# A change to a kernel

A Trainium2 kernel in raw Bass. Each change is traced through the code before it is run; then its result is given, and at the end why.

## The inputs

From the reference program:

~~~python
D_MODEL = 1024
BATCH = 1
SEQ = 1024
DEPTH = 1
N_MIXERS = 3
RMS_EPS = 1e-6
BLOCK = 128
NEG = -1e30
SWA_HEAD_DIM = 64
SWA_HEADS = D_MODEL // SWA_HEAD_DIM
SWA_KV_HEADS = SWA_HEADS // 8
SWA_GROUP = SWA_HEADS // SWA_KV_HEADS
WINDOW = 128
SB_HEAD_DIM = 64
SB_HEADS = D_MODEL // SB_HEAD_DIM
RET_QK_DIM = 256
RET_HEADS = D_MODEL // RET_QK_DIM
RET_V_DIM = 2 * RET_QK_DIM
D_FF = 4 * D_MODEL
N_A = len(range(0, DEPTH, N_MIXERS))
N_B = len(range(1, DEPTH, N_MIXERS))
N_C = len(range(2, DEPTH, N_MIXERS))
GRID_W = 64
CTX_LEN = 256
MLA_HEADS = 8
QK_NOPE = 64
QK_ROPE = 32
QK_DIM = QK_NOPE + QK_ROPE
V_DIM = 64
Q_LORA = 384
KV_LORA = 256
ROPE_THETA = 10000.0
Q_BLOCK = 128
F_GROUPS = 4
F_GROUP_DIM = 128
D_F = F_GROUPS * F_GROUP_DIM
OFF_Q = 0
OFF_KV = OFF_Q + Q_LORA
OFF_KPE = OFF_KV + KV_LORA
OFF_F = OFF_KPE + QK_ROPE
OFF_GA = OFF_F + D_F
OFF_GB = OFF_GA + D_MODEL
N_IN = OFF_GB + D_MODEL
N_EXPERTS = 16
D_EXPERT = 512
CAPACITY_FACTOR = 2
EPS = 1e-6
def setup_inputs(seed=0):
    out = dict(first_inputs(seed))
    for name, value in second_inputs(seed + 1).items():
        if name != "x":
            out[name + "_2"] = value
    return out
def setup_inputs(seed=0):
    import zlib
    import numpy as np
    out = dict(_drawn_inputs(seed))
    spreads = {}
    factors = {'attn_norm': 5.4,
     'mlp_norm': 3.021,
     'final_norm': 2.885,
     'swa_sinks': 2.858,
     'ctx_2': 8.0,
     'c_ctx_2': 8.0,
     'b_mod_2': 4.457,
     'norm1_g_2': 8.0,
     'q_a_norm_g_2': 8.0,
     'kv_a_norm_g_2': 8.0,
     'w_q_up_2': 4.603,
     'q_norm_g_2': 8.0,
     'k_norm_g_2': 8.0,
     'norm2_g_2': 8.0}
    for name, (base, spread) in spreads.items():
        noise = np.random.default_rng([zlib.crc32(name.encode()), seed]).standard_normal(out[name].shape)
        drawn = base * np.exp(spread * noise) if base else spread * noise
        out[name] = __import__('jax').numpy.asarray(drawn.astype(out[name].dtype))
    for name, factor in factors.items():
        out[name] = (out[name] * factor).astype(out[name].dtype)
    return out
~~~

## The kernel

This version passes the check below. Parts that the changes do not touch are left out, as marked.

~~~python
from contextlib import ExitStack
import numpy as np
import concourse.bass as bass
from concourse import mybir
F32 = mybir.dt.float32
F32R = mybir.dt.float32r
U32 = mybir.dt.uint32
ALU = mybir.AluOpType
ACT = mybir.ActivationFunctionType
AX = mybir.AxisListType
P = 128
T = 1024
TC = 256
TA = T + TC
EPS = 1e-6
KB = 1024
MLA_SCALE = 96.0 ** -0.5
O_CONST = 0
O_RING = 7 * KB
N_RAW, N_HL = 3, 4
O_HL = O_RING + N_RAW * 4 * KB
O_X = O_HL + N_HL * 8 * KB
O_U = O_X + 32 * KB
O_V = O_U + 64 * KB
ARENA = O_V + 60 * KB
class Eng:
    def __init__(self, e):
        self.e, self.met = e, {}
    def wait_ge(self, sem, value):
        if self.met.get(id(sem), 0) < value:
            self.met[id(sem)] = value
            self.e.wait_ge(sem, value)
class Steps:
    def __init__(self, sem):
        self.sem, self.value, self.taken = sem, {}, 0
    def plan(self, *steps):
        for s in steps:
            assert s not in self.value, s
            self.value[s] = len(self.value) + 1
# ... lines 40 to 43 left out
    def one(self, *step):
        self.taken += 1
        assert self.value[step] == self.taken, (step, self.value[step], self.taken)
        return self.sem, 1
class Loads:
    def __init__(self, sem):
        self.sem = sem
    def at(self, n):
        return self.sem, 16 * n
class Stage:
    def __init__(self, sem, name, pool=True):
        self.pe, self.act, self.dve = (Steps(sem(f"{name}_{e}")) for e in ("products", "act", "dve"))
        self.pool = Steps(sem(f"{name}_pool")) if pool else None
def build(nc, A, out):
    ctx = ExitStack()
    with ctx:
        _program(nc, A, out, ctx)
# ... lines 61 to 66 left out
def _program(nc, A, out, ctx):
    def sem(name):
        return ctx.enter_context(nc.semaphore(name))
    base = (nc.sbuf_base + 31) // 32 * 32
    ctx.enter_context(nc.sbuf_tensor("arena", [P, ARENA // 4], F32))
    psum = ctx.enter_context(nc.psum_tensor("psum", [P, 8, 512], F32))
    def at(name, shape, off, dt=F32):
        return nc.alloc_sbuf_tensor_at(name, [P] + list(shape), dt, offset=base + off)
    def pair(name, shape, off_hi, off_lo):
        return at(name + "_hi", shape, off_hi, F32R), at(name + "_lo", shape, off_lo, F32R)
    def bank(b, lo=0, hi=512):
        return psum[:, b, lo:hi]
    def two(b, c0=0, c1=1024):
        return psum[:, b:b + 2, :].rearrange("p b n -> p (b n)")[:, c0:c1]
    def half(i):
        return slice(512 * i, 512 * i + 512)
    ident = at("ident", [128], O_CONST)
    ones = at("ones", [128], O_CONST + 512)
    vec = at("vec", [128], O_CONST + 1024)
    mod = at("mod", [64], O_CONST + 1536)
    gq = at("gq", [96], O_CONST + 2048)
    gk = at("gk", [96], O_CONST + 2048 + 384)
    rope = at("rope", [8, 64], O_CONST + 3072)
    small = at("small", [128], O_CONST + 5120)
    st = at("st", [4, 16], O_CONST + 5632)
    modb = at("modb", [64], O_CONST + 5888)
    G1, G2, GF = vec[:, 0:8], vec[:, 8:16], vec[:, 16:24]
    N1, N2 = vec[:, 24:32], vec[:, 32:40]
    GQA, GKVA = vec[:, 40:43], vec[:, 43:45]
# ... lines 96 to 98 left out
    INV1024, INV384, INV256 = vec[:, 113:114], vec[:, 114:115], vec[:, 115:116]
# ... lines 100 to 105 left out
    def next_banks(n=1, but=()):
        b = turn[0]
        while b + n > 8 or set(but) & set(range(b, b + n)):
# ... lines 109 to 119 left out
    class Tile:
        def __init__(self, name, i, width, done):
            self.name, self.i, self.width, self.done = name, i, width, done
# ... lines 123 to 128 left out
    def tile(name, i, done, width=1024):
        tiles.append(Tile(name, i, width, done))
        return len(tiles) - 1
    def place_tiles(ring, first_ring, few, n_few):
        assert n_few % few == 0
        slot_last, place_last, count = {}, {}, {}
        for t, x in enumerate(tiles):
            x.slot = t % N_RAW if t < first_ring else ring[(t - first_ring) % len(ring)]
            x.place = t % few if t < n_few else (t - n_few) % N_HL
            x.raw_before, x.place_before = slot_last.get(x.slot), place_last.get(x.place)
            x.load = count[x.slot] = count.get(x.slot, 0) + 1
            slot_last[x.slot], place_last[x.place] = t, t
    def load_tile(sp, t):
# ... lines 142 to 144 left out
        for mark in (w_raw_free[x.slot] or ()) if x.load == 1 else ():
            sp.wait_ge(*mark)
        sp.e.dma_start(w_raw[x.slot][:, 0:x.width], A[x.name][x.i]).then_inc(w_in[x.slot].sem, 16)
    made = {"hi": 0, "lo": 0}
    resume_at = {}
    def make_hi(act, upto):
        while made["hi"] <= min(upto, len(tiles) - 1):
            x = tiles[made["hi"]]
            act.wait_ge(*w_in[x.slot].at(x.load))
# ... lines 154 to 157 left out
            act.e.activation(w_hl[x.place][0][:, 0:x.width], w_raw[x.slot][:, 0:x.width], ACT.Copy).then_inc(w_hi, 1)
            made["hi"] += 1
    def make_lo(dve, upto):
        while made["lo"] <= min(upto, len(tiles) - 1):
            x = tiles[made["lo"]]
            dve.wait_ge(w_hi, made["lo"] + 1)
            hi, lo = w_hl[x.place]
            dve.e.tensor_tensor(lo[:, 0:x.width], w_raw[x.slot][:, 0:x.width], f(hi[:, 0:x.width]),
                                ALU.subtract).then_inc(w_lo, 1)
            made["lo"] += 1
    def use(pe, t):
        pe.wait_ge(w_lo, t + 1)
        return w_hl[tiles[t].place]
    def cols(w, k, n):
        return w[0][:, k * n:(k + 1) * n], w[1][:, k * n:(k + 1) * n]
# ... lines 173 to 181 stand in the diff
        def plan_banks(self, but=()):
            self.b = next_banks(self.banks, but)
        def buf(self, k):
            return self.sq[1 + k % (len(self.sq) - 1) if k else 0][:, 0:self.w]
        def square(self, act, k, x, *marks):
            for mark in marks:
                act.wait_ge(*mark)
            before = k - (len(self.sq) - 1)
            if before > 0:
                act.wait_ge(*self.s.dve(self.name, "add", before))
            scale = 1.0 if self.scale is None else self.scale[:, k:k + 1]
            act.e.activation(self.buf(k), x, ACT.Square, scale=scale).then_inc(*self.s.act.one(self.name, "sq", k))
        def add(self, dve, k):
            dve.wait_ge(*self.s.act(self.name, "sq", k))
# ... lines 196 to 199 left out
        def sums(self, pe):
            claim(pe, self.b_sum)
            last = (self.s.dve(self.name, "add", self.n - 1) if self.n > 1 else self.s.act(self.name, "sq", 0))
            pe.wait_ge(*last)
            for tb in range(self.nb):
                m = pe.e.matmul(psum[:, self.b_sum, tb:tb + 1], self.sq[0][:, tb * P:(tb + 1) * P], self.inv,
                                start=tb == 0, stop=tb == self.nb - 1, skip_group_check=True)
            m.then_inc(*self.s.pe.one(self.name, "sum"))
            hand_over(self.b_sum, 1, self.s.act(self.name, "sd"))
        def root(self, act, *marks):
# ... lines 210 to 221 stand in the diff
            dve.e.tensor_tensor(dg[:, 0:self.nb, :], ident_rows(self.nb), by_block(r, self.nb),
                                ALU.mult).then_inc(*self.s.dve.one(self.name, "dg"))
        def rows(self, pe, dg):
            claim(pe, self.b, self.banks)
            pe.wait_ge(*self.s.dve(self.name, "dg"))
            for i in range(self.banks):
                w = min(4, self.nb - 4 * i)
                m = pe.e.matmul(psum[:, self.b + i, 0:w * P], ones[:],
                                dg[:, 4 * i:4 * i + w, :].rearrange("p a b -> p (a b)"), start=True, stop=True)
            m.then_inc(*self.s.pe.one(self.name, "row"))
        def row(self):
            return psum[:, self.b:self.b + self.banks, :].rearrange("p b n -> p (b n)")[:, 0:self.w]
        def plan_steps(self):
            self.s.act.plan(*[(self.name, "sq", k) for k in range(self.n)])
            self.s.dve.plan(*[(self.name, "add", k) for k in range(1, self.n)])
            self.plan_end()
        def plan_end(self):
            self.s.act.plan((self.name, "sd"))
            self.s.dve.plan((self.name, "rs"), (self.name, "dg"))
            self.s.pe.plan((self.name, "sum"), (self.name, "row"))
    class Apply:
        def __init__(self, name, nm, gain, src, dst, n=8, shift=None):
            self.name, self.nm, self.gain, self.src, self.dst, self.n, self.shift = name, nm, gain, src, dst, n, shift
            s = nm.s
            for k in range(n + 1):
                if k < n:
                    s.dve.plan((name, "t", k))
                if k and not self.of_pool(k - 1):
                    s.dve.plan((name, "lo", k - 1))
            s.act.plan(*[(name, "hi", k) for k in range(n)])
            if s.pool:
                s.pool.plan(*[(name, "lo", k) for k in range(n) if self.of_pool(k)])
        def of_pool(self, k):
            return self.shift is None and k % 3 == 1 and self.nm.s.pool is not None
        def done(self, k):
            return (self.nm.s.pool if self.of_pool(k) else self.nm.s.dve)(self.name, "lo", k)
        def tmp(self, k):
            return tmp[k % 2][:, 0:self.nm.w]
        def on_dve(self, dve, x_marks, *marks):
            s = self.nm.s
            dve.wait_ge(*s.pe(self.nm.name, "row"))
            for mark in marks:
                dve.wait_ge(*mark)
            for k in range(self.n + 1):
                if k < self.n:
# ... lines 267 to 270 left out
                    dve.e.scalar_tensor_tensor(self.tmp(k), self.src(k), self.gain[:, k:k + 1], self.nm.row(),
# ... lines 272 to 274 left out
        def lo(self, eng, k):
            s, (hi, lo) = self.nm.s, self.dst(k)
# ... lines 277 to 280 left out
        def on_act(self, act, *marks):
            s = self.nm.s
            for mark in marks:
                act.wait_ge(*mark)
            for k in range(self.n):
                act.wait_ge(*s.dve(self.name, "t", k))
                hi = self.dst(k)[0]
# ... lines 288 to 292 left out
        def on_pool(self, pool):
            for k in range(self.n):
                if self.of_pool(k):
                    self.lo(pool, k).then_inc(*self.nm.s.pool.one(self.name, "lo", k))
    X = at("X", [8, 1024], O_X)
    x_in = [Loads(sem(f"x_in{i}")) for i in range(4)]
    sq = [at(f"sq{i}", [1024], O_V + (48 + 4 * i) * KB) for i in range(3)]
    dg = at("dg", [8, P], O_V + 56 * KB)
# ... lines 301 to 304 left out
    R = [at(f"R{i}", [1024], O_X + (16 + 4 * i) * KB) for i in range(2)]
    si = Stage(sem, "in")
    nm1 = Norm("n1", si, 8, sq, INV1024)
    nm1.plan_banks()
    nm1.plan_steps()
    u1 = Apply("u", nm1, G1, lambda k: X[:, k, :], lambda k: ch(U, k))
# ... lines 311 to 316 left out
    def in_sp(sp):
        for i in range(4):
            sp.e.dma_start(X[:, 2 * i:2 * i + 2, :], A["xT"][:, 2 * i:2 * i + 2, :]).then_inc(x_in[i].sem, 16)
    def in_pool(pool):
        for dst, src in ((ident, "ident"), (ones, "ones"), (vec, "vec"), (gq, "gq"), (gk, "gk"), (rope, "rope")):
            pool.e.dma_start(dst[:], A[src]).then_inc(consts.sem, 16)
        u1.on_pool(pool)
    def in_act(act):
# ... lines 325 to 327 left out
        nm1.root(act)
        u1.on_act(act)
    def in_dve(dve):
        for k in range(1, 8):
            nm1.add(dve, k)
        make_lo(dve, T_V)
        nm1.diag(dve, dg)
# ... lines 335 to 338 left out
    def in_pe(pe):
        pe.wait_ge(*consts.at(6))
        nm1.sums(pe)
        nm1.rows(pe, dg)
# ... lines 343 to 346 left out
        for k in range(8):
            pe.wait_ge(*u1.done(k))
            for i in range(2):
                mk = mm3(pe.e, bank(kv_b[i]), cols(wk, k, 128), ch(U, k, 512 * i, 512 * i + 512), k == 0, k == 7)
            if k == 7:
                mk.then_inc(*si.pe.one("k"))
            for i in range(2):
                mv = mm3(pe.e, bank(kv_b[2 + i]), cols(wv, k, 128), ch(U, k, 512 * i, 512 * i + 512), k == 0, k == 7)
# ... lines 355 to 360 left out
    EX = [at(f"EX{z}", [8, 2, 256], O_X + 16 * z * KB) for z in range(2)]
# ... lines 362 to 370 left out
    B_T, B_O = vt_b, (kv_b[2], kv_b[3])
# ... lines 372 to 451 left out
    def v_blocks(i, x):
        src = bank(B_T[i]).rearrange("p (n h d) -> p n h d", n=4, h=2)
# ... lines 454 to 456 left out
    def swa_pool(pool):
        for z in range(2):
            pool.wait_ge(*si.dve("u", "t", 7))
            pool.e.dma_start(bS[z][:], A["bias"][z]).then_inc(bias_in[z].sem, 16)
# ... lines 461 to 464 left out
        for j in range(-1, 6):
# ... lines 466 to 471 left out
            if j + 3 < 8:
                pool.wait_ge(*sw.dve("max", j + 1, 7, 1))
                pool.e.dma_start(bS[(j + 3) % 2][:], A["bias"][j + 3]).then_inc(bias_in[(j + 3) % 2].sem, 16)
# ... lines 475 to 484 left out
    def spill(pool, j, i):
        for x, o in enumerate((Ohi, Olo)):
            pool.e.dma_start(A["os"][x, j, :, half(i)].bitcast(F32R), o[:, half(i)]).then_inc(spill_out[i].sem, 16)
    def reload(pool, j):
        for x in range(2):
            pool.e.dma_start(O1[x][:, j, :], A["os"][x, j].bitcast(F32R)).then_inc(spill_in[j // 5].sem, 16)
    def swa_act(act):
# ... lines 492 to 519 left out
        for i in range(2):
            src, d = v_blocks(i, 0)
            act.wait_ge(*sw.pe("vt", i))
            act.wait_ge(*sw.dve("vz0", 0))
            act.e.activation(d, src, ACT.Copy).then_inc(*sw.act.one("vh", i))
# ... lines 525 to 573 left out
    def swa_dve(dve):
# ... lines 575 to 602 left out
        for i in range(2):
            dve.wait_ge(*sw.act("vh", i))
            dve.wait_ge(*sw.dve("vz0", 1))
            src, d0 = v_blocks(i, 0)
            dve.e.tensor_tensor(v_blocks(i, 1)[1], src, f(d0), ALU.subtract).then_inc(*sw.dve.one("vl", i))
        make_lo(dve, T_Q[1])
        queries(0, 1)
        for j in range(-1, 9):
            for s in range(8):
# ... lines 612 to 655 left out
                if s == 0 and now:
                    dve.wait_ge(*sw.act("sink", j))
                    dve.e.tensor_tensor(sink_e, sink_e, ssum(j), ALU.add).then_inc(*sw.dve.one("sum", j))
                    dve.wait_ge(*sw.dve("sum", j))
                    if j:
                        dve.wait_ge(*sw.act("wide", j - 1))
                    dve.e.reciprocal(rden, sink_e).then_inc(*sw.dve.one("inverse", j))
# ... lines 663 to 787 left out
    def so_pool(pool):
        for i in range(4):
            pool.wait_ge(*sw.pe("turn", 6 + i // 2, 7))
            pool.e.dma_start(X[:, 2 * i:2 * i + 2, :], A["xT"][:, 2 * i:2 * i + 2, :]).then_inc(xr_in[i].sem, 16)
# ... lines 792 to 886 left out
    def row_load(pool, who):
        if who:
            pool.wait_ge(*ml.dve("mod", 95))
        else:
            pool.wait_ge(*so.pe("n2", "sum"))
        pool.e.dma_start(srow[:], A[("c_b", "cc_b")[who]]).then_inc(srow_in.sem, 16)
    def mod_load(pool, n):
        if n < 128:
            if n > 1:
                pool.wait_ge(*ml.dve("mod", n - 2))
            else:
                pool.wait_ge(*so.pe("n2", "sum"))
            pool.e.dma_start(mraw[n % 2][:], A["w_mod"][mod_jobs[n][1]]).then_inc(mraw_in[n % 2].sem, 16)
# ... lines 900 to 904 left out
    def mod_step(dve, n):
        who, i = mod_jobs[n]
# ... lines 907 to 909 left out
        dst = (modb if i % 2 else mod)[:, c:c + 1]
        dve.e.tensor_tensor_reduce(mraw[n % 2][:], mraw[n % 2][:], srow[:, half(i % 2)], 1.0, 0.0, ALU.mult, ALU.add,
                                   dst).then_inc(*ml.dve.one("mod", n))
# ... lines 913 to 1033 left out
    def final_pe(pe):
# ... lines 1035 to 1043 left out
        for y, (b, g) in enumerate(((f_rb, dg), (f_rb1, dgg))):
            claim(pe, b, 2)
            pe.wait_ge(*fn.dve("dg", y))
# ... lines 1047 to 1052 left out
    def final_act(act):
        act.wait_ge(*fn.pe("sums"))
        act.e.activation(s1, psum[:, fs_b, 0:8], ACT.Sqrt, bias=EPSV).then_inc(*fn.act.one("sd", 1))
        act.wait_ge(*fn.dve("ms", 1))
        act.e.activation(s2, ms, ACT.Sqrt, bias=EPSV).then_inc(*fn.act.one("sd", 2))
# ... lines 1058 to 1061 left out
    def final_dve(dve):
# ... lines 1063 to 1073 left out
        dve.wait_ge(*fn.act("sd", 1))
        e.reciprocal(r1, s1).then_inc(*fn.dve.one("r1"))
        dve.wait_ge(*fn.dve("r1"))
        e.tensor_tensor(ms, psum[:, fs_b, 8:16], r1, ALU.mult).then_inc(*fn.dve.one("ms", 0))
        dve.wait_ge(*fn.dve("ms", 0))
        e.tensor_tensor(ms, ms, r1, ALU.mult).then_inc(*fn.dve.one("ms", 1))
        dve.wait_ge(*fn.act("sd", 2))
        e.reciprocal(r2, s2).then_inc(*fn.dve.one("r2"))
# ... lines 1082 to 1084 left out
        for y, (g, r) in enumerate(((dg, r12), (dgg, r1))):
            e.tensor_tensor(g[:], ident_rows(8), by_block(r, 8), ALU.mult).then_inc(*fn.dve.one("dg", y))
# ... lines 1087 to 1133 left out
    def four_pool(pool):
        pool.wait_ge(*fn.pe("sums"))
        pool.e.dma_start(cdr[:], A["dft_c"]).then_inc(cd_in.sem, 16)
        for k in range(8):
            pool.wait_ge(*fo.dve("x1", k))
            pool.e.dma_start(A["x1s"][:, k, :], X[:, k, :]).then_inc(x1_out[k // 2].sem, 16)
# ... lines 1140 to 1186 left out
    def four_pe(pe):
# ... lines 1188 to 1191 left out
        for k in range(8):
            pe.wait_ge(*fn.dve("lo", k))
            for g in range(2):
                for i in range(2):
                    m = mm3(pe.e, bank(f_b[g, i]), cols(ws[g], k, 128), ch(U, k, 512 * i, 512 * i + 512),
# ... lines 1197 to 1202 left out
        for g in range(4):
            if g > 1:
                w = use(pe, T_F[g])
                for i in range(2):
                    b = f_b[g, i]
                    claim(pe, b)
                    for k in range(8):
                        m = mm3(pe.e, bank(b), cols(w, k, 128), ch(U, k, 512 * i, 512 * i + 512), k == 0, k == 7)
# ... lines 1211 to 1247 left out
    for j in range(8):
        if j == 1:
            nc_ = Norm("nc", gb, 8, csq, INV1024, width=TC)
            nc_.plan_banks()
            nc_.plan_steps()
            for k in range(8):
                gb.dve.plan(("ct", k))
                gb.act.plan(("ch", k))
# ... lines 1256 to 1265 left out
    def gates_b_pool(pool):
        pool.wait_ge(*fo.pe("dft", 15))
        pool.e.dma_start(cT[:], A["ctxT"]).then_inc(ctx_in.sem, 16)
        for j in range(8):
            pool.wait_ge(*gb.dve("fo", j, 1))
            pool.e.dma_start(A["ts"][j], tsb[j % 2][:]).then_inc(ts_out[j % 2].sem, 16)
    def gates_b_act(act):
        for j in range(8):
            if j == 1:
                for k in range(8):
                    nc_.square(act, k, cT[:, k, :], ctx_in.at(1))
                nc_.root(act)
                for k in range(8):
                    act.wait_ge(*gb.dve("ct", k))
                    act.e.activation(HC[0][:, k, :], ctmp[k % 2][:], ACT.Identity,
                                     bias=CSH1[:, k:k + 1]).then_inc(*gb.act.one("ch", k))
# ... lines 1282 to 1289 left out
    def gates_b_dve(dve):
        for j in range(8):
            if j == 1:
                for k in range(1, 8):
                    nc_.add(dve, k)
                nc_.diag(dve, cdg)
                dve.wait_ge(*gb.pe("nc", "row"))
                for k in range(8):
# ... lines 1298 to 1301 left out
                    dve.wait_ge(*gb.act("ch", k))
                    dve.e.scalar_tensor_tensor(HC[1][:, k, :], ctmp[k % 2][:], CSH1[:, k:k + 1], f(HC[0][:, k, :]),
                                               ALU.add, ALU.subtract).then_inc(*gb.dve.one("cl", k))
            make_lo(dve, T_FO[j] + 3)
# ... lines 1306 to 1312 left out
    def gates_b_pe(pe):
        for j in range(8):
            if j == 1:
                nc_.sums(pe)
                nc_.rows(pe, cdg)
                hand_over(nc_.b, 1, gb.dve("ct", 7))
            w = use(pe, T_GB[j])
            for i in range(2):
                b = gb_b[j, i]
                claim(pe, b)
                for k in range(8):
                    m = mm3(pe.e, bank(b), cols(w, k, 128), ch(U, k, 512 * i, 512 * i + 512), k == 0, k == 7)
# ... lines 1325 to 1327 left out
            for i in range(2):
                b = fo_b[j, i]
                claim(pe, b)
                for g in range(4):
                    pe.wait_ge(*fo.dve("y", g, i))
                    m = mm3(pe.e, bank(b), cols(w, g, 128), ch(Y, g, 512 * i, 512 * i + 512), g == 0, g == 3)
                m.then_inc(*gb.pe.one("fo", j, i))
                hand_over(b, 1, gb.dve("fo", j, i))
    cqr = at("cqr", [3, 1024], O_X)
    ckr = at("ckr", [2, TA], O_X + 12 * KB)
    kpe = at("kpe", [10, 32], O_X + 30 * KB)
    kpT = at("kpT", [TA], O_V)
    cq = pair("cq", [3, 1024], O_V + 32 * KB, O_V + 44 * KB)
    ck = pair("ck", [2, TA], O_V + 8 * KB, O_V + 18 * KB)
# ... lines 1342 to 1348 stand in the diff
    la_b, kp_b, ga_b = {}, {}, {}
    T_QA, T_KVA, T_GA = [], [], []
    for k in range(3):
        for i in range(2):
            la_b["q", k, i] = next_banks()
            la.pe.plan(("q", k, i))
            la.dve.plan(("q", k, i))
        la.act.plan(("nq", "sq", k))
        if k:
            la.dve.plan(("nq", "add", k))
        T_QA.append(tile("w_qa", k, la.pe("q", k, 1)))
    n_q = Norm("nq", la, 3, sq3, INV384)
    class Norm1(Norm):
        def buf(self, k):
            return self.sq[0][:, 0:self.w]
        def square(self, act, k, x, *marks):
            for mark in marks:
                act.wait_ge(*mark)
            if k:
                act.wait_ge(*self.s.pe(self.name, "part", k - 1))
            act.e.activation(self.buf(k), x, ACT.Square).then_inc(*self.s.act.one(self.name, "sq", k))
        def part(self, pe, k):
            if k == 0:
                claim(pe, self.b_sum)
            pe.wait_ge(*self.s.act(self.name, "sq", k))
            for tb in range(self.nb):
                m = pe.e.matmul(psum[:, self.b_sum, tb:tb + 1], self.sq[0][:, tb * P:(tb + 1) * P], self.inv,
                                start=k == 0 and tb == 0, stop=k == self.n - 1 and tb == self.nb - 1,
                                skip_group_check=True)
            m.then_inc(*self.s.pe.one(self.name, ("part", "sum")[k == self.n - 1], *([] if k == self.n - 1 else [k])))
# ... lines 1379 to 1385 stand in the diff
            la_b["k", k, i] = next_banks(1, held)
            la.pe.plan(("k", k, i))
            la.dve.plan(("k", k, i))
        la.act.plan(("nk", "sq", k), ("ncc", "sq", k))
        la.pe.plan(*([("nk", "part", 0), ("ncc", "part", 0)] if k == 0 else [("nk", "sum"), ("ncc", "sum")]))
        T_KVA.append(tile("w_kva", k, la.pe("k", k, 2)))
    for i in range(3):
        kp_b[i] = next_banks(1, held)
        la.pe.plan(("kp", i))
        la.act.plan(("kp", i))
    T_KPE = tile("w_kpe", 0, la.pe("kp", 2), 256)
# ... lines 1397 to 1426 stand in the diff
        if j == 1:
            return [la.pe("nk", "sum")]
        if j in (2, 3):
            return [ga_out[0].at(1) if j == 2 else a_c.done(0), a_c.done(1)]
        return [a_c.done(0), a_c.done(1)] if j == 4 else [ga_out[ga_slot(j)].at((j - 3) // 2)]
    def ga_act(act, j):
        make_hi(act, min(T_GA[j] + 3, T_VUP))
        for mark in ga_before(j):
            act.wait_ge(*mark)
        for i in range(2):
# ... lines 1437 to 1442 stand in the diff
            b = ga_b[j, i]
            claim(pe, b)
            for k in range(8):
                m = mm3(pe.e, bank(b), cols(w, k, 128), ch(U, k, 512 * i, 512 * i + 512), k == 0, k == 7)
            m.then_inc(*la.pe.one("ga", j, i))
            hand_over(b, 1, la.act("ga", j, i))
    def latent_pe(pe):
        for k in range(3):
            w = use(pe, T_QA[k])
            for i in range(2):
                b = la_b["q", k, i]
                claim(pe, b)
                for kc in range(8):
                    m = mm3(pe.e, bank(b), cols(w, kc, 128), ch(U, kc, 512 * i, 512 * i + 512), kc == 0, kc == 7)
                m.then_inc(*la.pe.one("q", k, i))
                hand_over(b, 1, la.dve("q", k, i))
        for k in range(2):
            w = use(pe, T_KVA[k])
            for i in range(3):
                b = la_b["k", k, i]
                claim(pe, b)
                for kc in range(8):
                    if i < 2:
                        m = mm3(pe.e, bank(b), cols(w, kc, 128), ch(U, kc, 512 * i, 512 * i + 512), kc == 0, kc == 7)
                    else:
                        pe.wait_ge(*gb.dve("cl", kc))
                        m = mm3(pe.e, bank(b, 0, 256), cols(w, kc, 128), ch(HC, kc, 0, 256), kc == 0, kc == 7)
                m.then_inc(*la.pe.one("k", k, i))
                hand_over(b, 1, la.dve("k", k, i))
            n_k.part(pe, k)
            n_c.part(pe, k)
        w = use(pe, T_KPE)
        for i, (src, c0, n) in enumerate(((U, 0, 512), (U, 512, 512), (HC, 0, 256))):
            b = kp_b[i]
            claim(pe, b)
            for kc in range(8):
                m = mm3(pe.e, psum[0:32, b, 0:n], cols(w, kc, 32), ch(src, kc, c0, c0 + n), kc == 0, kc == 7)
            m.then_inc(*la.pe.one("kp", i))
            hand_over(b, 1, la.act("kp", i))
        claim(pe, kt_b)
        for i in range(3):
            pe.wait_ge(*la.act("kp", i))
        for n in range(10):
            m = pe.e.transpose(psum[:, kt_b, 32 * n:32 * n + 32], kpT[0:32, n * P:n * P + P], ident[0:32, 0:32])
# ... lines 1487 to 1499 stand in the diff
            make_hi(act, T_QA[k] + 3)
            n_q.square(act, k, cqr[:, k, :], la.dve("q", k, 1))
        for k in range(2):
            make_hi(act, T_KVA[k] + 3)
            n_k.square(act, k, ckr[:, k, 0:T], la.dve("k", k, 2))
            n_c.square(act, k, ckr[:, k, T:TA], la.dve("nq", "add", 2))
        make_hi(act, T_KPE + 3)
        for i, n in enumerate((512, 512, 256)):
            act.wait_ge(*la.pe("kp", i))
# ... lines 1509 to 1522 stand in the diff
            make_lo(dve, T_QA[k] + 3)
            for i in range(2):
                dve.wait_ge(*la.pe("q", k, i))
                dve.wait_ge(*gb.pe("fo", 7, 1))
                dve.e.tensor_copy(cqr[:, k, half(i)], bank(la_b["q", k, i])).then_inc(*la.dve.one("q", k, i))
            if k:
                n_q.add(dve, k)
        for k in range(2):
            make_lo(dve, T_KVA[k] + 3)
            for i in range(3):
                w = (512, 512, 256)[i]
                dve.wait_ge(*la.pe("k", k, i))
                dve.e.tensor_copy(ckr[:, k, 512 * i:512 * i + w], bank(la_b["k", k, i], 0, w)).then_inc(
                    *la.dve.one("k", k, i))
        make_lo(dve, T_KPE + 3)
# ... lines 1538 to 1555 stand in the diff
    rot = at("rot", [256], O_V + 58 * KB)
    ss = small[:, 0:80]
    rs8 = at("rs8", [80], O_V + 59 * KB)
    VV = at("VV", [10, 8, P], O_U, F32R)
    vq = VV[:].rearrange("p n (c b) (a d) -> p n c (b a) d", c=4, a=2)
    hd = Stage(sem, "heads")
# ... lines 1562 to 1575 left out
    hd.dve.plan(("gq",))
    for who, nb in (("q", 8), ("k", 10)):
        hd.act.plan(*[("sq" + who, n) for n in range(nb)], ("sd" + who,))
        hd.dve.plan(*[("ss" + who, n) for n in range(nb)], ("rs" + who,))
        for n in range(nb):
            hd.dve.plan(("r" + who, n), ("g" + who, n))
            if n < 8:
                hd.pool.plan(*[(x + who, n) for x in ("rot0", "rot1", "cos", "sum")])
    for j in range(3, 8):
        plan_ga(j)
# ... lines 1586 to 1590 left out
    T_VUP = tile("w_vup", 0, hd.pe("v", 9))
    def q_done(n):
        return hd.pool("sumq", n)
    def k_done(n):
        return hd.pool("sumk", n) if n < 8 else hd.dve("gk", n)
    def heads_pe(pe):
        for i3 in range(3):
            w = use(pe, T_QUP[i3])
            for k in range(3):
                pe.wait_ge(*a_q.done(k))
            for n2 in range(4):
                b = q_b[i3, n2]
                claim(pe, b)
                for i in range(2):
                    n = 2 * n2 + i
                    for k in range(3):
                        m = mm3(pe.e, bank(b, 256 * i, 256 * i + 256), ch(cq, k, n * P, n * P + P), cols(w, k, 256),
# ... lines 1608 to 1611 left out
        for x in (a_k, a_c):
            for k in range(2):
                pe.wait_ge(*x.done(k))
        for n in range(10):
            b = k_b[n]
            claim(pe, b)
            for k in range(2):
                m = mm3(pe.e, bank(b), ch(ck, k, n * P, n * P + P), cols(w, k, 512), k == 0, k == 1)
            m.then_inc(*hd.pe.one("k", n))
            hand_over(b, 1, (hd.act if n % 2 else hd.dve)("k", n))
        for j in range(3, 8):
            ga_pe(pe, j)
        w = use(pe, T_VUP)
        for n in range(10):
            b = v_b[n]
            claim(pe, b)
            for k in range(2):
                m = mm3(pe.e, bank(b), ch(ck, k, n * P, n * P + P), cols(w, k, 512), k == 0, k == 1)
            m.then_inc(*hd.pe.one("v", n))
            hand_over(b, 1, hd.dve("v", n))
    def q_copy(i3, n2):
        return (Q[:, 2 * n2:2 * n2 + 2, 256 * i3:256 * i3 + 256],
                bank(q_b[i3, n2]).rearrange("p (a c) -> p a c", a=2))
    def k_copy(n):
        return (K_[:, n, :].rearrange("p (h d) -> p h d", h=8)[:, :, 0:64],
# ... lines 1637 to 1640 left out
    def squares(act, D, who, nb):
        for n in range(nb):
# ... lines 1643 to 1652 left out
            else:
                act.wait_ge(*ga_out[0].at(2))
            act.e.activation(sA[n % 2][:], D[:, n, :], ACT.Square).then_inc(*hd.act.one("sq" + who, n))
        act.wait_ge(*hd.dve("ss" + who, nb - 1))
        if who == "k":
            act.wait_ge(*hd.dve("rq", 7))
        act.e.activation(rs8[:, 0:8 * nb], ss[:, 0:8 * nb], ACT.Sqrt, bias=EPSV, scale=1.0 / 96).then_inc(
            *hd.act.one("sd" + who))
    def heads_act(act):
# ... lines 1662 to 1665 left out
                act.wait_ge(*hd.pe("q", i3, n2))
                act.e.activation(d, s, ACT.Copy).then_inc(*hd.act.one("q", i3, n2))
        make_hi(act, T_KUP + 3)
        for n in range(1, 10, 2):
            d, s = k_copy(n)
            act.wait_ge(*hd.pe("k", n))
# ... lines 1672 to 1685 stand in the diff
                dve.wait_ge(*hd.act("sdq"))
            dve.e.tensor_reduce(ss[:, 8 * n:8 * n + 8], sA[n % 2][:].rearrange("p (h d) -> p h d", h=8), AX.X,
                                ALU.add).then_inc(*hd.dve.one("ss" + who, n))
        dve.wait_ge(*hd.act("sd" + who))
        dve.e.reciprocal(rs8[:, 0:8 * nb], rs8[:, 0:8 * nb]).then_inc(*hd.dve.one("rs" + who))
        dve.wait_ge(*hd.dve("rs" + who))
        dve.wait_ge(*hd.dve("gq"))
        for n in range(nb):
            Dn = D[:, n, :].rearrange("p (h d) -> p h d", h=8)
            dve.e.tensor_tensor(Dn, Dn, rs8[:, 8 * n:8 * n + 8].unsqueeze(2).to_broadcast([P, 8, 96]),
                                ALU.mult).then_inc(*hd.dve.one("r" + who, n))
# ... lines 1697 to 1702 stand in the diff
            for n2 in (0, 2):
                d, s = q_copy(i3, n2)
                dve.wait_ge(*hd.pe("q", i3, n2))
                dve.e.tensor_copy(d, s).then_inc(*hd.dve.one("q", i3, n2))
        make_lo(dve, T_KUP + 3)
        for n in range(0, 10, 2):
            d, s = k_copy(n)
            dve.wait_ge(*hd.pe("k", n))
# ... lines 1711 to 1720 stand in the diff
            dve.e.tensor_tensor(d, s, f(v_copy(n, 0)[0]), ALU.subtract).then_inc(*hd.dve.one("v", n))
    def rotate(pool, D, who, n):
        Dn = D[:, n, :].rearrange("p (h d) -> p h d", h=8)
        Dr = Dn[:, :, 64:96].rearrange("p h (a s i) -> p h a s i", a=2, s=2)
        Rt = rot[:].rearrange("p (h a s i) -> p h a s i", h=8, a=2, s=2)
        tb = rope[:, n, :]
        sn = tb[:, 32:64].rearrange("p (a s i) -> p a s i", a=2, s=2)
        pool.wait_ge(*hd.dve("g" + who, n))
        if (who, n) != ("q", 0):
            pool.wait_ge(*hd.pool("sum" + (who if n else "q"), n - 1 if n else 7))
# ... lines 1731 to 1738 left out
        pool.e.tensor_tensor(Dn[:, :, 64:96], Dn[:, :, 64:96], rot[:].rearrange("p (h d) -> p h d", h=8),
                             ALU.add).then_inc(*hd.pool.one("sum" + who, n))
    def heads_pool(pool):
        for n in range(10):
            pool.wait_ge(*la.dve("kpe"))
            pool.wait_ge(*hd.pe("q", 2, 3))
            pool.wait_ge(*ga_out[1].at(1))
            pool.wait_ge(*la.pe("ncc", "row"))
            pool.e.tensor_copy(K_[:, n, :].rearrange("p (h d) -> p h d", h=8)[:, :, 64:96],
                               kpe[:, n, :].unsqueeze(1).to_broadcast([P, 8, 32])).then_inc(*hd.pool.one("kpe", n))
        for n in range(8):
# ... lines 1750 to 1757 stand in the diff
    qT = [pair(f"qT{i}", [1024], hl_place(1 + i), hl_place(1 + i) + 4 * KB) for i in range(2)]
    kT2 = [pair(f"kT2_{i}", [TA], O_V + 10 * i * KB, O_V + (10 * i + 5) * KB) for i in range(2)]
    PB = [at(f"PB{i}", [TA], o) for i, o in enumerate([O_U + (40 + 5 * i) * KB for i in range(4)]
                                                      + [O_V + 20 * KB])]
    MP = [pair(f"MP{i}", [512], o, o + 2 * KB) for i, o in enumerate((O_U + 60 * KB, hl_place(3),
                                                                      hl_place(3) + 4 * KB, O_X + 24 * KB))]
    o_low = [at(f"o_low{i}", [256], O_V + (25 + i) * KB) for i in range(2)]
    wide = [at(f"wide{i}", [4, P], O_X + (28 + 2 * i) * KB) for i in range(2)]
    nmx = small[:, 0:8]
    rinv = small[:, 8:24]
    S = psum[:, 0:5, :].rearrange("p b n -> p (b n)")
# ... lines 1769 to 1773 left out
    def s_of(m, c0=0, c1=TA):
        return S[:, TA * (m % 2) + c0:TA * (m % 2) + c1]
# ... lines 1776 to 1871 left out
    def o_col(c):
        return Q[:, :, 192 * c:192 * c + 128]
    def heads_of(who):
        return (Q, 8, qT) if who == "turn_q" else (K_, 10, kT2)
    def o_split(c):
        return [at_s.dve("split", c)] * 2 if c < 3 else [at_s.dve("split", 3, i) for i in range(2)]
    def attn_pe(pe):
        def turn_heads(who, h, i):
            D, nb, _ = heads_of(who)
            t_free(pe, who, h, i)
            for n in range(4 * i, min(4 * i + 4, nb)):
                pe.wait_ge(*(q_done(n) if who == "turn_q" else k_done(n)))
                m = pe.e.transpose(psum[0:96, t_bank(who, h, i), (n - 4 * i) * P:(n - 4 * i + 1) * P],
                                   D[:, n, 96 * h:96 * h + 96], ident[:])
# ... lines 1886 to 1942 left out
    def attn_act(act):
        def turn_heads(who, h, i):
            D, nb, dst = heads_of(who)
# ... lines 1946 to 1949 left out
            else:
                act.wait_ge(*hd.pe("v", 9))
                for s in range(2, 4):
                    act.wait_ge(*ga_out[s].at(s))
# ... lines 1954 to 2008 left out
    def attn_dve(dve):
        def turn_heads(who, h, i):
            D, nb, dst = heads_of(who)
# ... lines 2012 to 2014 left out
            dve.e.tensor_tensor(lo, psum[0:96, t_bank(who, h, i), 0:w], f(hi), ALU.subtract).then_inc(
# ... lines 2016 to 2038 left out
        for n in STEPS:
# ... lines 2040 to 2063 left out
            if is_invert(n):
# ... lines 2065 to 2068 left out
                dve.e.reciprocal(rinv, msum(c)).then_inc(*at_s.dve.one("inverse", c))
# ... lines 2070 to 2110 left out
    def merge_pool(pool):
        pool.wait_ge(*at_s.dve("split", 3, 1))
        for i in range(4):
            pool.wait_ge(*x1_out[i].at(2))
            pool.e.dma_start(X[:, 2 * i:2 * i + 2, :], A["x1s"][:, 2 * i:2 * i + 2, :]).then_inc(x1_in[i].sem, 16)
        for s in range(2):
            pool.wait_ge(*ts_out[s].at(4))
        for s, n in enumerate((2, 1, 2, 3)):
            pool.wait_ge(*ga_out[s].at(n))
        for j in range(8):
            if j > 1:
                pool.wait_ge(*mg.dve("ga", j - 2, 1))
            pool.e.dma_start(gal[j % 2][:], A["gas"][j]).then_inc(ga_in[j % 2].sem, 16)
            if j > 1:
                pool.wait_ge(*mg.dve("sum", j - 2))
            pool.e.dma_start(tsl[j % 2][:], A["ts"][j]).then_inc(ts_in[j % 2].sem, 16)
    def o_of(c, x):
        return oT[x][:, c, :].rearrange("p (b q) -> p b q", b=8)
    def merge_act(act):
        for j in range(8):
            make_hi(act, T_AO[j] + 3)
            act.wait_ge(*mg.dve("sum", j))
# ... lines 2133 to 2137 left out
    def merge_dve(dve):
        for j in range(8):
# ... lines 2140 to 2148 left out
            dve.wait_ge(*mg.dve("ga", j, 1))
            dve.wait_ge(*ts_in[z].at(j // 2 + 1))
            dve.e.tensor_tensor(mtm[z][:], mtm[z][:], tsl[z][:], ALU.add).then_inc(*mg.dve.one("sum", j))
# ... lines 2152 to 2199 left out
    row = [at(f"row{i}", [1024], O_V + (40 + 4 * i) * KB) for i in range(5)]
# ... lines 2201 to 2226 left out
    def router_pool(pool):
        pool.e.dma_start(wr[:], A["w_r"]).then_inc(wr_in.sem, 16)
        for r in range(16):
            pool.wait_ge(*rt.act("row", r))
            dst = A["h2s"] if r < 8 else out
            n = r % 8
            pool.e.dma_start(dst[n * P:n * P + P, :], row[r % 5][:]).then_inc(row_out[r % 5].sem, 16)
# ... lines 2234 to 2252 left out
    def router_dve(dve):
# ... lines 2254 to 2266 left out
        e.tensor_reduce(su8, aff[:], AX.X, ALU.add).then_inc(*rt.dve.one("sum"))
        dve.wait_ge(*rt.dve("sum"))
        e.reciprocal(su8, su8).then_inc(*rt.dve.one("inv"))
        dve.wait_ge(*rt.dve("inv"))
# ... lines 2271 to 2289 left out
        e.tensor_copy(gcol[:], psum[:, top_b, 0:16]).then_inc(*rt.dve.one("gcol"))
        e.tensor_copy(icol[:], psum[:, top_b, 16:32]).then_inc(*rt.dve.one("icol"))
        e.tensor_tensor(dg2[:], ident_rows(8), by_block(GT2, 8), ALU.mult).then_inc(*rt.dve.one("dg2"))
    def router_pe(pe):
# ... lines 2294 to 2313 left out
        for r in range(16):
            src, n = (H2, X)[r // 8], r % 8
# ... lines 2316 to 2325 left out
        pe.e.transpose(psum[:, top_b, 16:32], idxf[0:16, :], ident[0:16, 0:16]).then_inc(*rt.pe.one("top"))
# ... lines 2327 to 2544 left out
def constants():
# ... lines 2546 to 2552 left out
    inv = (1.0 / (np.float32(10000.0) ** (np.arange(8, dtype=np.float32) / np.float32(8)))).astype(np.float32)
# ... lines 2554 to 2622 left out
def kernel(**inputs):
# ... lines 2624 to 2626 left out
    arrays, A = {}, {}
    for name, a in lay_out(**{k: np.asarray(v) for k, v in inputs.items()}).items():
        arrays[f"in_{name}"] = a
        A[name] = nc.dram_tensor(f"in_{name}", a.shape, F32, kind="ExternalInput").ap()
    for name, shape in SCRATCH.items():
        A[name] = nc.dram_tensor(name, shape, F32, kind="Internal").ap()
# ... lines 2633 to 2636 left out
~~~

## The check

Each version is built for the chip and then run in the instruction-level simulator with its race detector on. The run must end, and the outputs must be finite and agree with the reference within bounds. A version can fail by a data race, a semaphore race, a deadlock, NaN or inf, wrong values, a read of memory that it has not written, or a refusal by the build. The simulator fills memory that was never written with NaN and refuses most reads of bytes that still belong to an earlier tile.

## Change 1, to the kernel above

~~~diff
--- before.py
+++ after.py
@@ -173,9 +173,10 @@
     def ch(t, k, c0=0, c1=1024):
         return t[0][:, k, c0:c1], t[1][:, k, c0:c1]
     class Norm:
-        def __init__(self, name, sg, n, sq, inv, width=T, slot=0, but=(), scale=None):
+        def __init__(self, name, sg, n, sq, inv, width=T, slot=0, but=(), scale=None, col=0):
             self.name, self.s, self.n, self.sq, self.inv, self.w, self.slot = name, sg, n, sq, inv, width, slot
             self.nb, self.scale = width // P, scale
+            self.col = slice(col, col + self.nb)
             self.banks = (self.nb + 3) // 4
             self.b_sum = next_banks(1, but)
             self.b = None
@@ -210,12 +211,12 @@
             act.wait_ge(*self.s.pe(self.name, "sum"))
             for mark in marks:
                 act.wait_ge(*mark)
-            act.e.activation(st[:, self.slot, 0:self.nb], psum[:, self.b_sum, 0:self.nb], ACT.Sqrt,
+            act.e.activation(st[:, self.slot, self.col], psum[:, self.b_sum, 0:self.nb], ACT.Sqrt,
                              bias=EPSV).then_inc(*self.s.act.one(self.name, "sd"))
         def diag(self, dve, dg, *marks):
-            r = st[:, self.slot + 1, 0:self.nb]
+            r = st[:, self.slot + 1, self.col]
             dve.wait_ge(*self.s.act(self.name, "sd"))
-            dve.e.reciprocal(r, st[:, self.slot, 0:self.nb]).then_inc(*self.s.dve.one(self.name, "rs"))
+            dve.e.reciprocal(r, st[:, self.slot, self.col]).then_inc(*self.s.dve.one(self.name, "rs"))
             dve.wait_ge(*self.s.dve(self.name, "rs"))
             for mark in marks:
                 dve.wait_ge(*mark)
@@ -1342,7 +1343,9 @@
     sq3 = [at(f"sq3_{i}", [1024], O_X + (22 + 4 * i) * KB) for i in range(2)]
     sqk = at("sqk", [1024], O_V + 56 * KB)
     dg3 = at("dg3", [8, P], O_V + 28 * KB)
-    gas = [at("gas0", [1024], O_X + 24 * KB), at("gas1", [1024], O_V + 56 * KB),
+    dgk = at("dgk", [8, P], O_X + 22 * KB)
+    dgc = at("dgc", [2, P], O_CONST + 6 * KB)
+    gas = [at("gas0", [1024], O_X + 26 * KB), at("gas1", [1024], O_V + 56 * KB),
            at("gas2", [1024], O_V), at("gas3", [1024], O_V + 4 * KB)]
     ga_out = [Loads(sem(f"ga_out{i}")) for i in range(4)]
     la = Stage(sem, "latent")
@@ -1379,7 +1382,7 @@
             if k == self.n - 1:
                 hand_over(self.b_sum, 1, self.s.act(self.name, "sd"))
     n_k = Norm1("nk", la, 2, [sqk], INV256, slot=2)
-    n_c = Norm1("ncc", la, 2, [sq3[1]], INV256, width=TC)
+    n_c = Norm1("ncc", la, 2, [sq3[1]], INV256, width=TC, col=8)
     held = (n_k.b_sum, n_c.b_sum)
     for k in range(2):
         for i in range(3):
@@ -1397,30 +1400,26 @@
     kt_b = next_banks(1, held)
     la.pe.plan(("kpt",))
     la.dve.plan(("kpe",))
-    def plan_norm_end(nm, name, n, gain, src, dst, but=()):
-        nm.plan_banks(but)
-        la.act.plan((nm.name, "sd"))
-        la.dve.plan((nm.name, "rs"), (nm.name, "dg"))
-        la.pe.plan((nm.name, "row"))
-        return Apply(name, nm, gain, src, dst, n=n)
-    la.pe.plan(("nq", "sum"))
-    a_q = plan_norm_end(n_q, "cq", 3, GQA, lambda k: cqr[:, k, :], lambda k: ch(cq, k), held)
-    a_k = plan_norm_end(n_k, "ck", 2, GKVA, lambda k: ckr[:, k, 0:T], lambda k: ch(ck, k, 0, T), held[1:])
-    a_c = plan_norm_end(n_c, "cc", 2, GKVA, lambda k: ckr[:, k, T:TA], lambda k: ch(ck, k, T, TA))
     def plan_ga(j):
         for i in range(2):
             ga_b[j, i] = next_banks()
             la.pe.plan(("ga", j, i))
             la.act.plan(("ga", j, i))
         T_GA.append(tile("w_ga", j, la.pe("ga", j, 1)))
-    for j in range(3):
+    la.pe.plan(("nq", "sum"))
+    for nm, but in ((n_q, held), (n_k, held), (n_c, held)):
+        nm.plan_banks(but)
+        la.act.plan((nm.name, "sd"))
+        la.dve.plan((nm.name, "rs"), (nm.name, "dg"))
+    plan_ga(0)
+    la.pe.plan(*[(x, "row") for x in ("nq", "nk", "ncc")])
+    a_q = Apply("cq", n_q, GQA, lambda k: cqr[:, k, :], lambda k: ch(cq, k), n=3)
+    a_k = Apply("ck", n_k, GKVA, lambda k: ckr[:, k, 0:T], lambda k: ch(ck, k, 0, T), n=2)
+    a_c = Apply("cc", n_c, GKVA, lambda k: ckr[:, k, T:TA], lambda k: ch(ck, k, T, TA), n=2)
+    for j in range(1, 3):
         plan_ga(j)
     def ga_slot(j):
         return j % 2 if j < 3 else 2 + j % 2
-    def ga_store(pool, j):
-        s = ga_slot(j)
-        pool.wait_ge(*la.act("ga", j, 1))
-        pool.e.dma_start(A["gas"][j], gas[s][:]).then_inc(ga_out[s].sem, 16)
     def ga_before(j):
         if j == 0:
             return [la.pe("nq", "sum"), la.pe("ncc", "sum")]
@@ -1437,6 +1436,9 @@
             act.wait_ge(*la.pe("ga", j, i))
             act.e.activation(gas[ga_slot(j)][:, half(i)], bank(ga_b[j, i]), ACT.Sigmoid).then_inc(
                 *la.act.one("ga", j, i))
+        s = ga_slot(j)
+        act.wait_ge(*la.act("ga", j, 1))
+        act.e.dma_start(A["gas"][j], gas[s][:]).then_inc(ga_out[s].sem, 16)
     def ga_pe(pe, j):
         w = use(pe, T_GA[j])
         for i in range(2):
@@ -1487,13 +1489,14 @@
         m.then_inc(*la.pe.one("kpt"))
         hand_over(kt_b, 1, la.dve("kpe"))
         n_q.sums(pe)
+        ga_pe(pe, 0)
         n_q.rows(pe, dg3)
         hand_over(n_q.b, 2, la.dve("cq", "t", 2))
-        n_k.rows(pe, dg3)
+        n_k.rows(pe, dgk)
         hand_over(n_k.b, 2, la.dve("ck", "t", 1))
-        n_c.rows(pe, dg3)
+        n_c.rows(pe, dgc)
         hand_over(n_c.b, 1, la.dve("cc", "t", 1))
-        for j in range(3):
+        for j in range(1, 3):
             ga_pe(pe, j)
     def latent_act(act):
         for k in range(3):
@@ -1509,14 +1512,15 @@
             act.e.activation(kpT[0:32, 512 * i:512 * i + n], psum[0:32, kp_b[i], 0:n], ACT.Copy).then_inc(
                 *la.act.one("kp", i))
         n_q.root(act)
+        n_k.root(act)
+        n_c.root(act)
+        ga_act(act, 0)
         for s in range(2):
             act.wait_ge(*ts_out[s].at(4))
         a_q.on_act(act)
-        n_k.root(act)
         a_k.on_act(act, la.pe("kpt"))
-        n_c.root(act, la.dve("nq", "dg"))
         a_c.on_act(act)
-        for j in range(3):
+        for j in range(1, 3):
             ga_act(act, j)
     def latent_dve(dve):
         for k in range(3):
@@ -1538,18 +1542,17 @@
         dve.wait_ge(*la.pe("kpt"))
         dve.e.tensor_copy(kpe[:].rearrange("p a b -> p (a b)"), bank(kt_b, 0, 320)).then_inc(*la.dve.one("kpe"))
         n_q.diag(dve, dg3)
+        n_k.diag(dve, dgk, la.pe("nq", "sum"))
+        n_c.diag(dve, dgc)
+        make_lo(dve, T_GA[0] + 3)
         a_q.on_dve(dve, lambda k: [])
-        n_k.diag(dve, dg3, la.pe("nq", "row"))
         a_k.on_dve(dve, lambda k: [], a_q.done(1), a_q.done(2))
-        n_c.diag(dve, dg3, la.pe("nk", "row"))
         a_c.on_dve(dve, lambda k: [], a_k.done(0), a_k.done(1))
-        for j in range(3):
+        for j in range(1, 3):
             make_lo(dve, min(T_GA[j] + 3, T_VUP))
     def latent_pool(pool):
         for ap in (a_q, a_k, a_c):
             ap.on_pool(pool)
-        for j in range(3):
-            ga_store(pool, j)
     Q = at("Q", [8, 768], O_X)
     K_ = at("K", [10, 768], O_V + 28 * KB)
     sA = [at(f"sA{i}", [768], O_X + (24 + 3 * i) * KB) for i in range(2)]
@@ -1672,14 +1675,15 @@
             act.wait_ge(*ga_out[1].at(1))
             act.e.activation(d, s, ACT.Copy).then_inc(*hd.act.one("k", n))
         squares(act, Q, "q", 8)
+        ga_act(act, 3)
         squares(act, K_, "k", 10)
-        for j in range(3, 8):
+        for j in range(4, 8):
             ga_act(act, j)
         for n in range(10):
             d, s = v_copy(n, 0)
             act.wait_ge(*hd.pe("v", n))
             act.e.activation(d, s, ACT.Copy).then_inc(*hd.act.one("v", n))
-    def norm_heads(dve, D, who, nb, gain):
+    def norm_heads(dve, D, who, nb, gain, lo_after):
         for n in range(nb):
             dve.wait_ge(*hd.act("sq" + who, n))
             if who == "k":
@@ -1697,6 +1701,8 @@
             dve.wait_ge(*hd.dve("r" + who, n))
             dve.e.tensor_tensor(Dn, Dn, gain[:].unsqueeze(1).to_broadcast([P, 8, 96]), ALU.mult).then_inc(
                 *hd.dve.one("g" + who, n))
+            if n in lo_after:
+                make_lo(dve, lo_after[n])
     def heads_dve(dve):
         for i3 in range(3):
             make_lo(dve, T_QUP[i3] + 3)
@@ -1711,10 +1717,8 @@
             dve.wait_ge(*ga_out[1].at(1))
             dve.e.tensor_copy(d, s).then_inc(*hd.dve.one("k", n))
         dve.e.tensor_scalar(gq[:], gq[:], MLA_SCALE, None, ALU.mult).then_inc(*hd.dve.one("gq"))
-        norm_heads(dve, Q, "q", 8, gq)
-        norm_heads(dve, K_, "k", 10, gk)
-        for j in range(3, 8):
-            make_lo(dve, min(T_GA[j] + 3, T_VUP))
+        norm_heads(dve, Q, "q", 8, gq, {6: T_GA[6]})
+        norm_heads(dve, K_, "k", 10, gk, {2: T_GA[7], 6: T_VUP})
         for n in range(10):
             d, s = v_copy(n, 1)
             dve.wait_ge(*hd.act("v", n))
@@ -1750,8 +1754,6 @@
             rotate(pool, Q, "q", n)
         for n in range(8):
             rotate(pool, K_, "k", n)
-        for j in range(3, 8):
-            ga_store(pool, j)
     F_AO = (len(tiles) - T_Q[7] - 1) % N_HL
     def hl_place(i):
         return O_HL + 8 * KB * ((F_AO + i) % N_HL)
~~~

### Trace

1. Hunks in order.
 - `Norm` gains `col`. `root` and `diag` index `st[:, slot, self.col]`.
 - New `dgk` at O_X+22 KB and `dgc` at O_CONST+6 KB. `gas0` moves from O_X+24 KB to O_X+26 KB.
 - `n_c` takes `col=8`.
 - Planning: three norm ends, then `plan_ga(0)`, rows, three `Apply`, `plan_ga(1..2)`. Row banks now all use `held`.
 - `ga_store` leaves Pool; `ga_act` issues the DMA on ACT.
 - `latent_pe`, `latent_act` and `latent_dve` are reordered, with gate 0 early.
 - Heads: `ga_act(act, 3)` sits between the squares, and `make_lo` moves inside `norm_heads`. Pool stores are gone.

2. `st` columns. `n_q` has slot 0, nb 8: rows 0 and 1, columns 0:8. `n_k` has slot 2: rows 2 and 3. `n_c` has slot 0, nb 2: rows 0 and 1, columns 8:10. `st` is [4, 16], so 10 fits. The dropped `la.dve("nq", "dg")` mark protected columns 0:2, which `n_c` no longer touches. Default `col=0` gives the old slice elsewhere.

3. Bytes. `cqr` covers O_X+0..12 KB, `ckr` 12..22, `dgk` 22..26 (= `sq3[0]`), `gas0` 26..30 (= `sq3[1]`), and `kpe` starts at 30. `modb` ends at 5888+256 = 6144, where `dgc` begins; `dgc` is 2·128·4 = 1024 bytes and ends at 7168 = O_RING. Whether an unprinted buffer also sits in that KiB is left out.

4. Does `dgk` overwrite live data? `n_q.sums` reads `sq3[0]`; `n_k.diag(dve, dgk, la.pe("nq", "sum"))` waits for it. The adds and squares on `sq3[0]` lie before that sum. Later, Q covers O_X+0..24 KB and `sA[0]` covers 24..27. The Q copies wait for `hd.pe("q", ...)`, and those products follow `n_k.rows` on PE, whose matmuls complete in program order per the Trainium skill's TensorE page. `sA` is written by ACT after those waits. Both overlaps are ordered.

5. Does `gas0` overwrite live data? `ga_before(0)` is `nq sum` and `ncc sum`. The last reader of `sq3[1]` is `n_c.part(pe, 1)`, the `ncc sum`. DVE's add 2 read it earlier, and `n_c.square` waits for that add. Reuse by j=2 waits for `ga_out[0].at(1)`. For the squares, the printed branch waits for `ga_out[0].at(2)`; its condition is left out, but old 24..28 and new 26..30 both meet `sA[0]` and `sA[1]`.

6. `dg3` and `dgc`: `dg3` now serves only `n_q`, so the marks `nq row` and `nk row` have nothing left to guard. `K_` starts at O_V+28 KB over `dg3`, and Pool waits for `ncc row`, behind `nq row` on PE.

7. Step counts, since `one` asserts the order.
 - ACT plan: squares, kp 0..2, `nq sd`, `nk sd`, `ncc sd`, ga 0 twice, cq hi ×3, ck ×2, cc ×2, ga 1, ga 2. `latent_act` emits the same.
 - DVE plan: kpe, then rs and dg for nq, nk, ncc, then the applies. Emission is equal.
 - PE plan: kpt, `nq sum`, ga 0 twice, three rows, ga 1, ga 2. Emission is equal.
 - Pool keeps one lo each for cq, ck, cc.

8. Can gate 0 stall PE ahead of the rows? `use(pe, T_GA[0])` needs lo of T_KPE+1; DVE did `make_lo(dve, T_KPE + 3)` before the diags, and ACT the matching hi. Its banks may be held sum banks, handed to `nk sd` or `ncc sd`; ACT emits those roots before `ga_act(act, 0)`, and they wait only for sums. If a row bank equals a gate bank, `rows` claims after `la.act("ga", 0, ...)`, which needs no row. The bodies of `claim` and `hand_over` are left out.

9. DVE's new `make_lo(dve, T_GA[0] + 3)` needs hi of tile T_KPE+4. ACT makes it at the top of `ga_act(0)`, before waiting for products. The HL place belonged to T_KPE (four earlier), done at `kp 2`. The raw slot belonged to T_GA[0] (three earlier), already split. No cycle appears.

10. Row banks: could `n_k.rows` wait for something behind it? An overlap with `n_q.b` waits for `cq t 2`, which needs `nq row`, ACT's cq hi and DVE past the three diags. None needs `nk row`. Closed by `a_q.on_dve` following the diags.

11. Stores on ACT. `act.wait_ge(*la.act("ga", j, 1))` precedes the DMA, and its count also covers half 0. A wait on the same engine's semaphore is needed and present. The Trainium skill's DMA page warns that two DMAs in flight on one semaphore can satisfy a wait early. Slot 0 has j=0, 2; slot 1 has j=1; slot 2 has j=4, 6; slot 3 has j=3, 5, 7. j=2 waits at(1), j=5 at(1), j=6 at(1), j=7 at(2), so one flies per slot. Merge's totals 2, 1, 2, 3 agree. The transfer is a plain fp32 copy, legal on ACT.

12. Removed Pool waits: did later Pool writes lean on `la.act("ga", 2, 1)`? `heads_pool` waits for `kpe`, `hd.pe("q", 2, 3)`, `ga_out[1].at(1)` and `ncc row` before writing K_ (O_V+28..58 KB), which covers cq, gas1, sqk and dg3. `rot` at 58 KB lies in gas1, under the same wait. After heads, `merge_pool` waits for `split 3` and every `ga_out`.

13. Gate 3 early. `ga_before(3)` waits for `a_c.done(0)` and `done(1)`; gas3 is O_V+4..8 KB, over kpT's tail, read before `kpt`. Taking T_GA[3] as T_KUP+1 (the planning lines are left out), `make_hi` reaches T_GA[6], whose place was T_KUP's: it waits for `hd.pe("k", 9)`. PE gets there because ACT and DVE finish their k copies before squares and norms. T_GA[3]'s lo comes from `make_lo(dve, T_KUP + 3)`.

14. DVE splits. q n=6: lo of T_GA[6] needs ACT in `ga_act(3)`; ACT has passed `sdq`, which needs only DVE's `ssq` steps. k n=2: lo of T_GA[7] needs `ga_act(4)`'s hi, after `sdk` and after PE's ga 3; `sdk` needs DVE's `ssk` and `rq 7`, both earlier. k n=6: T_VUP's hi comes in `ga_act(5)`, after PE's ga 4, whose lo exists. ga 5 likewise was split early. ga 6 uses the q n=6 split. No wait points forward, and all splits stay in tile order.

15. Weighing: assertions, banks, columns and store counts all agree. The riskiest new access is DVE's write of `dgk` over `sq3[0]`, closed by the `la.pe("nq", "sum")` mark. The remaining doubt is the unprinted tenancy of O_CONST+6 KB and the hidden bank helpers. The forecast is a pass.

Verdict before the run: it passes the check (chance of passing: 85 in 100).

### Result

The version passed the check. It also gave the right result on a Trainium2 chip.

## Why change 1 passed

A near version failed with a data race:

~~~text
RaceCondition: Single-core race (core 0)
WRITE(Q_166) without proper synchronization with prior op READ(gas0_162) that updates ga_out0 to 32, but this WRITE only waited on ga_out0 >= 16. The prior op is SDMA packets on HWDGE queue of Activation (qActDynamicHW) engines 0,1,2,3,4,5,6,7,8,9,10,11,12,13,14,15 (#2 on engine 0).
Prior Instruction I-3099 : ACT DMACopy wait:S[latent_act]>=26 out=[dt.float32@gas_set+262144:[[1024, 128], [1, 1024]]] in=[dt.float32@gas0_162_set:[[1024, 128], [1, 1024]]] queue=qActDynamicHW mode=Copy oob_is_err=True cce_op=AluOpType.bypass single_packet=False ant_dge_precooked=True  update:S[ga_out0]+=16
[cut]
~~~

From that version to this one:

~~~diff
--- before.py
+++ after.py
@@ -1344,7 +1344,7 @@
     sqk = at("sqk", [1024], O_V + 56 * KB)
     dg3 = at("dg3", [8, P], O_V + 28 * KB)
-    dgk = at("dgk", [8, P], O_X + 26 * KB)
+    dgk = at("dgk", [8, P], O_X + 22 * KB)
     dgc = at("dgc", [2, P], O_CONST + 6 * KB)
-    gas = [at("gas0", [1024], O_X + 22 * KB), at("gas1", [1024], O_V + 56 * KB),
+    gas = [at("gas0", [1024], O_X + 26 * KB), at("gas1", [1024], O_V + 56 * KB),
            at("gas2", [1024], O_V), at("gas3", [1024], O_V + 4 * KB)]
     ga_out = [Loads(sem(f"ga_out{i}")) for i in range(4)]
~~~

The tight place is the memory that Q reuses. Q is [8, 768] fp32 at `O_X`, 24 KiB, while the second store from `gas0` (gates 0 and 2 share that slot) may still be in flight. The Q copies printed wait for `hd.pe("q", i3, n2)`, and no printed wait there asks for the full count of `ga_out[0]`. What keeps this version right is `at("gas0", [1024], O_X + 26 * KB)`: gas0 covers 26 to 30 KiB and misses Q. Of the printed tensors first written in the heads stage, only `sA` (24 to 30 KiB) meets it, and the squares have `act.wait_ge(*ga_out[0].at(2))`.

The near version put gas0 at 22 KiB, so 22 to 24 KiB lay in Q. Its message names exactly that: a write of Q_166 that had waited for `ga_out0` >= 16 against a read of gas0_162 that takes it to 32. The store's wait, `latent_act` >= 26, is the step of gate 2's second half.

`dgk` took the place at 22 KiB. It also overlaps Q, but its readers are the matmuls of `n_k.rows(pe, dgk)`, which precede the Q products on PE, and the Q copies wait for those products. The rule comes from the message and the code: a compute engine may rewrite a buffer only once it knows that the DMA that reads it is complete, as the squares do before `sA` by waiting for the full count, `ga_out[0].at(2)`. The Trainium skill's DMA page says the same of the full count.

The trace in hindsight. The forecast was right. Step 4 decided it for `dgk` over Q, by PE order. Step 5 placed `gas0` at 26 to 30 KiB against `sA` and cited the `ga_out[0].at(2)` wait. Neither step says that gas0 must stay clear of Q, the limit that the near version broke; steps 3 and 4 hold the numbers for it.

Step 12 is false in "K_ (O_V+28..58 KB), which covers cq, gas1, sqk and dg3": gas1 and sqk are 56 to 60 KiB, so K_ covers only half of each. `rot` and `rs8` lie in the other half, behind the gas1 wait or later.

Step 5's branch condition, step 8's `claim` and `hand_over`, step 13's tile numbers and step 3's tenancy of O_CONST+6 KB rested on left-out lines. The pass settles these for this program.

To carry over. When a scratch buffer with an asynchronous store moves, list every later tensor over its new bytes and check that each first write waits for the last store's full count. A buffer read only by matmuls can be safe at an address where a stored one is not.
